# A change to a kernel

A Trainium2 kernel in raw Bass. Each change is traced through the code before it is run; then its result is given, and at the end why.

## The inputs

From the reference program:

~~~python
D_MODEL = 1024
BATCH = 1
SEQ = 512
DEPTH = 1
D_CONV = D_MODEL
CONV_WIDTH = 3
HEAD_DIM = 64
N_HEADS = D_MODEL // HEAD_DIM
N_KV_HEADS = N_HEADS // 8
GROUP = N_HEADS // N_KV_HEADS
WINDOW = 128
BLOCK = 128
N_BUCKETS = 32
MAX_DISTANCE = 128
D_FF = 4 * D_MODEL
EPS = 1e-6
NEG_INF = -1e30
Q_COLS = N_HEADS * HEAD_DIM
KV_COLS = N_KV_HEADS * HEAD_DIM
IN_COLS = 3 * D_CONV + Q_COLS + 2 * KV_COLS + 2 * D_MODEL
SPLITS = (D_CONV, 2 * D_CONV, 3 * D_CONV,
          3 * D_CONV + Q_COLS,
          3 * D_CONV + Q_COLS + KV_COLS,
          3 * D_CONV + Q_COLS + 2 * KV_COLS,
          3 * D_CONV + Q_COLS + 2 * KV_COLS + D_MODEL)
kernel_name = "hybrid_conv_swa_gated_block"
_drawn_inputs = setup_inputs
def setup_inputs(seed: int = 0) -> dict:
    key = jax.random.key(seed)
    ks = jax.random.split(key, 14)
    f32 = jnp.float32
    nrm = lambda k, shape, scale: jax.random.normal(k, shape, f32) * scale
    return {
        "x": nrm(ks[0], (BATCH, SEQ, D_MODEL), 1.0),
        "attn_norm_g": 1.0 + nrm(ks[1], (DEPTH, D_MODEL), 0.05),
        "w_in": nrm(ks[2], (DEPTH, D_MODEL, IN_COLS), D_MODEL ** -0.5),
        "conv_w": nrm(ks[3], (DEPTH, CONV_WIDTH, D_CONV), CONV_WIDTH ** -0.5),
        "w_conv_out": nrm(ks[4], (DEPTH, D_CONV, D_MODEL), D_CONV ** -0.5),
        "attn_sinks": nrm(ks[5], (DEPTH, N_HEADS), 0.5),
        "rel_bias": nrm(ks[6], (N_BUCKETS, N_HEADS), 0.5),
        "w_attn_out": nrm(ks[7], (DEPTH, Q_COLS, D_MODEL), Q_COLS ** -0.5),
        "w_o": nrm(ks[8], (DEPTH, D_MODEL, D_MODEL), D_MODEL ** -0.5),
        "mlp_norm_g": 1.0 + nrm(ks[9], (DEPTH, D_MODEL), 0.05),
        "w_up": nrm(ks[10], (DEPTH, D_MODEL, D_FF), D_MODEL ** -0.5),
        "w_down": nrm(ks[11], (DEPTH, D_FF, D_MODEL), D_FF ** -0.5),
        "final_norm_g": 1.0 + nrm(ks[12], (D_MODEL,), 0.05),
    }
def setup_inputs(seed=0):
    import zlib
    import numpy as np
    out = dict(_drawn_inputs(seed))
    spreads = {}
    factors = {'attn_sinks': 8.0}
    for name, (base, spread) in spreads.items():
        noise = np.random.default_rng([zlib.crc32(name.encode()), seed]).standard_normal(out[name].shape)
        drawn = base * np.exp(spread * noise) if base else spread * noise
        out[name] = __import__('jax').numpy.asarray(drawn.astype(out[name].dtype))
    for name, factor in factors.items():
        out[name] = (out[name] * factor).astype(out[name].dtype)
    return out
~~~

## The kernel

This version passes the check below. Parts that the changes do not touch are left out, as marked.

~~~python
from contextlib import ExitStack
import numpy as np
import concourse.bass as bass
from concourse import mybir
F32 = mybir.dt.float32
F32R = mybir.dt.float32r
ALU = mybir.AluOpType
ACT = mybir.ActivationFunctionType
P = 128
D = 1024
T = 512
KT = D // P
TB = T // P
HEADS, KV, HD = 16, 2, 64
# ... lines 15 to 18 left out
SCALE = HD ** -0.5
# ... lines 20 to 27 left out
STAGES = 12
# ... lines 29 to 82 left out
class Pass:
    def __init__(self, reg, first, end):
        self.reg, self.first, self.end = reg, first, end
def at(f, x, step, it):
    if isinstance(it, int):
        return f(x + step * it)
    v = [f(x + step * i) for i in range(it.first, it.end)]
    slope = v[1] - v[0]
    assert all(b - a == slope for a, b in zip(v, v[1:]))
    return it.reg * slope + (v[0] - slope * it.first)
def keys_of(n):
    return ((1,), P) if isinstance(n, int) and n == 0 else ((0, 1), 0)
def index(it):
    return it if isinstance(it, int) else it.reg
def first_of(it):
    return it if isinstance(it, int) else it.first
def build(nc, x, attn_norm_g, w_in, conv_w, w_conv_out, attn_sinks, rel_bias, w_attn_out, w_o,
          mlp_norm_g, w_up, w_down, final_norm_g, out):
    ctx = ExitStack()
    with ctx:
        base = -(-nc.sbuf_base // 64) * 64
        top = [base]
        def place(name, shape, dt=F32, offset=None):
            size = 4 * int(np.prod(shape[1:]))
            if offset is None:
                offset = top[0]
                top[0] = -(-(offset + size) // 64) * 64
            return nc.alloc_sbuf_tensor_at(name, shape, dt, offset=offset)
# ... lines 111 to 115 left out
        h = place("h", [P, 2, KT, T], F32R)
        qa_at = top[0]
        qa = place("qa", [P, KT, T])
        y = place("y", [P, KT, T])
        ao = place("ao", [P, 4, T], offset=qa_at + 4 * KT * T)
        one_at = top[0]
        bias = place("bias", [P, HEADS, 2 * P])
        qs = place("qs", [P, KT, 2, P], F32R)
        khi = place("khi", [P, KV, T], F32R)
        vnat = place("vnat", [P, TB, KV * HD])
        xn = place("xn", [P, TB, D], offset=one_at)
        mixed = place("mixed", [P, KT, T], offset=one_at)
        hid = place("hid", [P, KT, T], offset=one_at)
        res = place("res", [P, TB, D], offset=one_at + 4 * KT * T)
        top[0] = max(top[0], one_at + 4 * 2 * KT * T)
        two_at = top[0]
        klo = place("klo", [P, KV, T], F32R)
# ... lines 133 to 135 left out
        pv_low = place("pv_low", [HD, T])
        slot_at = [two_at + 2 * KT * T * i for i in range(3)]
        s_hi_tile = [place(f"s_hi_tile{i}", [P, 4, 2 * P], F32R, offset=o) for i, o in enumerate(slot_at)]
        s_lo_tile = [place(f"s_lo_tile{i}", [P, 4, 2 * P], F32R, offset=o + 2 * 4 * 4 * P) for i, o in enumerate(slot_at)]
        top[0] = max(top[0], two_at + 4 * 2 * KT * T)
        raw += [place(f"raw{i}", [P, 1024], offset=two_at + 6 * KT * T + 4 * 1024 * (i - 4)) for i in range(4, 6)]
        ta_at = top[0]
        ta = place("ta", [P, 2, T])
        tz_at = top[0]
        tz = place("tz", [P, 2, T + 2])
        ty_at = top[0]
        ty = place("ty", [P, 2, T])
        rbc = place("rbc", [P, TB, P], offset=ty_at + 4 * T)
        zc11, zc12, zc22 = (place(n, [P, 4, 2 * P], offset=o) for n, o in
                            (("zc11", ta_at), ("zc12", tz_at), ("zc22", ty_at)))
        b2_sum, b1_sum = (place(n, [P, 4, 2 * P], offset=two_at + 6 * KT * T + o) for n, o in
                          (("b2_sum", 0), ("b1_sum", KT * T)))
        m2_sum, m1_sum = (place(n, [P, 4, 2 * P], offset=o) for n, o in (("m2_sum", ta_at), ("m1_sum", tz_at)))
        gfin = place("gfin", [P, D], offset=ty_at)
# ... lines 155 to 160 left out
        home_raw = [place(f"home_raw{i}", [P, 2048], offset=o) for i, o in enumerate(home_at)]
        home_lo = [place(f"home_lo{i}", [P, 2048], F32R, offset=o) for i, o in enumerate(home_at)]
        high = [place(f"high{i}", [P, 2048], F32R, offset=o) for i, o in enumerate(high_at)]
        h2_at = [h_at, h_at + BUF, qa_at + 2 * BUF, qa_at + 3 * BUF, h_at + 2 * BUF, two[3], h_at + 3 * BUF]
        h2_hi = [place(f"h2_hi{i}", [P, 4, 2 * P], F32R, offset=o) for i, o in enumerate(h2_at)]
        h2_lo = [place(f"h2_lo{i}", [P, 4, 2 * P], F32R, offset=o + BUF // 2) for i, o in enumerate(h2_at)]
        h2_sum = [place(f"h2_sum{i}", [P, 4, 2 * P], offset=o + BUF // 2) for i, o in enumerate(h2_at)]
        h2_a11, h2_a12, h2_a21, h2_a22 = (place(n, [P, 4, 2 * P], offset=o) for n, o in (
            ("h2_a11", h2_at[M5]), ("h2_a12", h2_at[M3]), ("h2_a21", h2_at[M7]), ("h2_a22", h2_at[N4] + BUF // 2)))
        hs_at = [qa_at + 2 * BUF, qa_at + 3 * BUF, two[3], two_at + 4 * KV * T + 4 * 8 * 2 * P]
        hs_hi = [place(f"hs_hi{i}", [P, 4, 2 * P], F32R, offset=o) for i, o in enumerate(hs_at)]
        hs_lo = [place(f"hs_lo{i}", [P, 4, 2 * P], F32R, offset=o + BUF // 2) for i, o in enumerate(hs_at)]
        hs_sum = [place(f"hs_sum{i}", [P, 4, 2 * P], offset=o + BUF // 2) for i, o in enumerate(hs_at)]
        hs_part = place("hs_part", [P, 4, 2 * P], offset=hs_at[0])
        g_hi, g_lo = (place(n, [P, 4, 2 * P], F32R, offset=ring[2] + o) for n, o in (("g_hi", 0), ("g_lo", BUF // 2)))
        ident = place("ident", [P, P])
        pcol = place("pcol", [P, 5 * KT])
        rbt = place("rbt", [HEADS, BUCKETS])
        rrow_at = top[0]
        prow = place("prow", [5 * KT, P])
        ext = place("ext", [HEADS, 3 * P])
        rrow = place("rrow", [P, T], offset=rrow_at)
# ... lines 183 to 188 stand in the diff
        ss3 = place("ss3", [P, 2, TB])
        rms3 = place("rms3", [P, 3, TB])
        top_m = place("top_m", [P, 2, 4])
        neg_m = place("neg_m", [P, 2, 4])
        snk_d = place("snk_d", [P, 2, 4])
        den = place("den", [P, 2, 4])
        tot = place("tot", [P, 2, 4])
        rec = place("rec", [P, 2, 4])
        g1, g2 = 0, KT
        bias_rows = nc.dram_tensor("bias_rows", (HEADS, 3 * P), F32)
        h_sums = nc.dram_tensor("h_sums", (4, 2, P, 8 * P), F32)
        pair = [ctx.enter_context(nc.psum_tensor(f"pair{i}", [P, 2, T], F32)) for i in range(4)]
        bank = [pair[i // 2][:, i % 2, :] for i in range(8)]
        def region(s, i):
            chain, n2 = ((1, 0), (3, 1), (1, 0))[s] if s < 3 else (0, 1) if is_up(s) else (1, 3)
            return {N2: n2, M5: 2, M3: 2}.get(i, chain)
        B_SC, B_PT, B_PV, B_VT = 2, 4, 6, 7
        def sem(name):
            return ctx.enter_context(nc.semaphore(name))
        x_in = [sem(f"x_in{b}") for b in range(TB)]
        raw_in = [sem(f"raw_in{i}") for i in range(6)]
        rows_in, table_in, bias_out, bias_in, out_done = (
            sem(n) for n in ("rows_in", "table_in", "bias_out", "bias_in", "out_done"))
        res_in = [sem(f"res_in{i}") for i in range(2)]
        hi_ready, lo_ready = sem("hi_ready"), sem("lo_ready")
        half_ready = [sem(f"half_ready{j}") for j in range(2)]
# ... lines 215 to 221 stand in the diff
        qs_hi, qs_ready, vs_hi, vs_ready = sem("qs_hi"), sem("qs_ready"), sem("vs_hi"), sem("vs_ready")
        qk_ready, logits, shift_ready, exp_ready = (sem(n) for n in
                                                    ("qk_ready", "logits", "shift_ready", "exp_ready"))
        tot_ready, rec_ready, p_ready = sem("tot_ready"), sem("rec_ready"), sem("p_ready")
        t_ready, pt_hi, pt_ready, pv_ready, pv_out = (sem(n) for n in
                                                      ("t_ready", "pt_hi", "pt_ready", "pv_ready", "pv_out"))
        low_out = sem("low_out")
        mix_lo, mix_hi, ao_gated = sem("mix_lo"), sem("mix_hi"), sem("ao_gated")
        merge_step, tile_step = sem("merge_step"), [sem(f"tile_step{j}") for j in range(2)]
        gated, ao_copied, sga = sem("gated"), sem("ao_copied"), sem("sga")
        hs_step, hs_split, hs_ready, hs_out = (sem(n) for n in ("hs_step", "hs_split", "hs_ready", "hs_out"))
        hs_in = [sem(f"hs_in{i}") for i in range(4)]
        rt_ready, h2_raw = sem("rt_ready"), sem("h2_raw")
        h2_sums, h2_split, h2_ready = sem("h2_sums"), sem("h2_split"), sem("h2_ready")
        ss2_ready, rr2_step, rbc_ready = sem("ss2_ready"), sem("rr2_step"), sem("rbc_ready")
        rrow_t, rrow_ready = sem("rrow_t"), sem("rrow_ready")
        b11_in, b22_in = sem("b11_in"), sem("b22_in")
        b12_in, b21_in = sem("b12_in"), sem("b21_in")
        m_hi, m_lo, t_sum = sem("m_hi"), sem("m_lo"), sem("t_sum")
        t1_base, t1_in, t3_in = sem("t1_base"), sem("t1_in"), sem("t3_in")
        copied, summed, relu_done = sem("copied"), sem("summed"), sem("relu_done")
        squared, s_sum, s_hi, s_lo = sem("squared"), sem("s_sum"), sem("s_hi"), sem("s_lo")
        prod, drained, gfin_in = sem("prod"), sem("drained"), sem("gfin_in")
        passed = sem("passed")
        root_done, root3_part, root3_done = sem("root_done"), sem("root3_part"), sem("root3_done")
        ss3_ready, fin_step = sem("ss3_ready"), sem("fin_step")
        gained, gained_late = sem("gained"), sem("gained_late")
        out_early, out_late = [sem(f"out_early{b}") for b in range(TB)], sem("out_late")
        def wait(eng, s, value):
            if not isinstance(value, int) or value > 0:
                eng.wait_ge(s, value)
        def wait_apart(eng, s, value):
            wait(eng, s, value)
            if not isinstance(value, int):
# ... lines 256 to 261 stand in the diff
            eng.wait_ge(prod, 14 * s + 2 * i + 2)
        def wait_strip(eng, s):
            eng.wait_ge(half_ready[1], s + 1)
        def weights(s, kh, nh):
            if s < 4:
                w, row, col = (w_conv_out, w_attn_out, w_in, w_o)[s], 0, COL_GA if s == 2 else 0
            elif is_up(s):
                w, row, col = w_up, 0, D * (s // 2 - 2)
            else:
                w, row, col = w_down, KT * (s // 2 - 2), 0
            return w.rearrange("(k p) n -> p k n", p=P)[:, cols(row + 4 * kh, 4), col + 512 * nh:col + 512 * nh + 512]
        def home_rows(home):
            return home_raw[home][:, :].rearrange("p (k n) -> p k n", k=4)
# ... lines 275 to 302 left out
        def _(sp):
            def load_chunk(c, step, it, src):
                its = [it] if isinstance(it, int) else range(it.first, it.end)
# ... lines 306 to 316 left out
            for b in range(TB):
                sp.dma_start(xn[:, b, :], x[b * P:(b + 1) * P, :]).then_inc(x_in[b], 16)
# ... lines 319 to 325 left out
            sp.wait_ge(xt_ready, TB)
            band = bass.AP(bias_rows, 0, [[1, P], [3 * P, HEADS], [1, 2 * P]])
            sp.dma_start(bias[:, :, :], band).then_inc(bias_in, 16)
# ... lines 329 to 340 left out
            def load_sum(k):
                for part, t in enumerate(gate_part(HS[k])):
# ... lines 343 to 389 left out
            sp.dma_start(gfin[:, :], bass.AP(final_norm_g.tensor, 0, [[0, P], [1, D]])).then_inc(gfin_in, 16)
# ... lines 391 to 402 left out
        def _(pool):
            g = nc.gpsimd
            g.memset(ident[:, :], 0.0).then_inc(ident_step, 1)
            g.memset(eps[:, :], EPS).then_inc(ident_step, 1)
            pool.wait_ge(ident_step, 2)
            g.affine_select(out=ident[:, :], in_=ident[:, :], compare_op=ALU.not_equal, fill=1.0, base=0,
                            pattern=[[-1, P]], channel_multiplier=1).then_inc(ident_step, 1)
            pool.wait_ge(x_in[TB - 1], 16)
# ... lines 411 to 423 left out
            for k in range(4):
                pool.wait_ge(hs_ready, k + 1)
                for part, t in enumerate((hs_hi[k], hs_lo[k])):
                    pool.dma_start(h_sums[k, part, :, :], f32(t[:, :, :]).rearrange("p k n -> p (k n)")
                                   ).then_inc(hs_out, 16)
            for s in range(STAGES):
                pool.wait_ge(b12_in, 16 * (s + 1))
                pool.dma_start(home_rows(home_of(s, "T3")), weights(s, 1, 1), accum_op=ALU.add).then_inc(t3_in, 16)
# ... lines 432 to 437 left out
                pool.dma_start(home_rows(home_of(s, "T1")), weights(s, 0, 1), accum_op=ALU.add).then_inc(t1_in, 16)
            def gain(b):
# ... lines 440 to 442 left out
                g.tensor_tensor(r, r, gfin[:, 512 * ch:512 * ch + 512], ALU.mult).then_inc(gained, 1)
# ... lines 444 to 448 left out
        def _(pe):
            mm = nc.tensor.matmul
            def transposed_strip(s, step, it, t, tstep, rhs, hooks={}, k_wait=None,
                                 bank_wait=None, by_chunk=False, swapped=False):
                first = first_of(it)
                w = wgt[weight_slot(s + step * first)][:, :, :].rearrange("p c (k n) -> p c k n", k=KT)
# ... lines 455 to 457 left out
                for q, (j, e) in enumerate(quarters):
                    if e == 0 and t + tstep * first > 0:
                        who = FREES[KINDS[t - 1 + tstep * first]][j]
# ... lines 461 to 466 left out
                    for k in range(4 * e, 4 * e + 4):
# ... lines 468 to 471 left out
                        mm(bank[j][:, :], wh, rhs[:, 0, k, :], start=(k == 0), stop=False)
                        mm(bank[j][:, :], wh, rhs[:, 1, k, :], start=False, stop=False)
                        last = mm(bank[j][:, :], wl, rhs[:, 0, k, :], start=False, stop=(k == KT - 1))
# ... lines 475 to 478 left out
            def scores(n, qd):
# ... lines 480 to 485 left out
                for i in range(4):
                    head = 4 * qd + i
                    acc = bank[B_SC + i // 2][:, 256 * (i % 2) + lo:256 * (i % 2) + 256]
# ... lines 489 to 493 left out
            def transpose_probs(n, qd):
# ... lines 495 to 497 left out
                for kb in kbs:
                    for i in range(4):
                        c = 2 * (i % 2) + i // 2
                        last = nc.tensor.transpose(bank[B_PT + kb][:, c * P:(c + 1) * P],
                                                   pr[:, qd % 2, i, kb * P:(kb + 1) * P], ident[:, :])
                    last.then_inc(t_ready, 2 // len(kbs))
            def values(n, qd):
                wait(pe, pt_ready, 8 * n + (2 * qd + 2))
                if qd == 0:
                    wait(pe, vs_ready, n + 1)
                wait(pe, pv_out, 4 * n + qd)
                kg = qd // 2
                steps = [(kb, part) for kb in keys_of(n)[0] for part in range(2)]
                for e, (kb, part) in enumerate(steps):
                    last = mm(bank[B_PV][:, :], vs[:, kb, kg, :, :].rearrange("p a d -> p (a d)"), pt[:, part, kb, :],
# ... lines 513 to 519 stand in the diff
            pe.wait_ge(ident_step, 3)
            idle_transposes(28)
# ... lines 522 to 528 stand in the diff
                if b == 0:
                    pe.wait_ge(rows_in, 16 * 3)
                    nc.tensor.transpose(bank[KT - 1][:, T - 5 * KT:T], prow[:, :], ident[0:5 * KT, 0:5 * KT]
                                        ).then_inc(par_t, 1)
# ... lines 533 to 539 stand in the diff
                for b in range(TB):
                    last = nc.tensor.transpose(bank[B_VT][:, b * P:(b + 1) * P], ty[:, 1, b * P:(b + 1) * P],
                                               ident[:, :])
                last.then_inc(vt_done, 1)
            with pe.Fori(0, 2) as i:
                it = Pass(i, 0, 2)
                transposed_strip(S_Q, 2, it, 1, 2, h)
                transposed_strip(S_Q + 1, 2, it, 2, 2, h)
            value_transposes()
            def mixer_block(n, it, before):
                def on(f, m, qd):
                    return lambda: f(m, qd)
                prev = before is not None
                transposed_strip(S_MIX, 3, it, 5, 3, h, hooks={
                    1: [on(values, before, 2)] if prev else [],
                    2: [on(scores, n, 0)] + ([on(transpose_probs, before, 3)] if prev else [])})
                transposed_strip(S_MIX + 1, 3, it, 6, 3, h, hooks={
                    0: ([on(values, before, 3)] if prev else []) + [on(scores, n, 1)],
# ... lines 558 to 567 left out
            def conv_gate_strips(first):
                for n in (first, first + 1):
# ... lines 570 to 572 left out
            def residual_transposes(i, j, r):
                for k in range(4):
                    for b in range(2):
                        last = nc.tensor.transpose(four(r)[:, k, b * P:(b + 1) * P],
                                                   res[:, 2 * i + b, 512 * j + k * P:512 * j + (k + 1) * P], ident[:, :])
                last.then_inc(rt_ready, 1)
            def row_transposes():
                pe.wait_ge(rbc_ready, 1)
                pe.wait_ge(h2_raw, 12)
                for b in range(TB):
                    last = nc.tensor.transpose(bank[7][:, b * P:(b + 1) * P], rbc[:, b, :], ident[:, :])
# ... lines 584 to 589 left out
            def up_product(s, i, fresh, between=None):
# ... lines 591 to 598 left out
                for kind in range(3):
                    if kind == 0:
# ... lines 601 to 603 left out
                        elif s == 2 and i in HS:
                            pe.wait_ge(hs_in[HS.index(i)], 32)
# ... lines 606 to 624 left out
            def product(s, i, fresh, between=None):
# ... lines 626 to 631 left out
                for at_, (b, kind) in enumerate(order):
# ... lines 633 to 746 left out
        def _(act):
# ... lines 748 to 753 left out
            def hi_chunks(s, step=0, it=0, chunks=(0, 1)):
                s1 = s + step * first_of(it)
                for e in chunks:
                    c, c1 = 2 * s + e, 2 * s1 + e
                    wait(act, raw_in[raw_slot(c1)], at(lambda v: 16 * raw_uses(v), c, 2 * step, it))
                    if e == 0:
                        slot_free(s - 2, step, it)
                    a(wgt[weight_slot(s1)][:, 0, 1024 * e:1024 * e + 1024], raw[raw_slot(c1)][:, :],
                      ACT.Copy).then_inc(hi_ready, 1)
            act.dma_start(prow[0:KT, :], attn_norm_g.rearrange("a (k p) -> (a k) p", p=P)).then_inc(rows_in, 16)
            act.dma_start(prow[KT:2 * KT, :], mlp_norm_g.rearrange("a (k p) -> (a k) p", p=P)).then_inc(rows_in, 16)
            act.dma_start(prow[2 * KT:5 * KT, :], conv_w.rearrange("a t (k p) -> (a t k) p", p=P)).then_inc(rows_in, 16)
            act.wait_ge(ident_step, 2)
# ... lines 767 to 783 stand in the diff
            act.wait_ge(half_ready[1], 1)
            for kg in range(KV):
                for up in range(2):
                    a(khi[HD * up:HD * up + HD, kg, :], bank[1][HD * kg:HD * kg + HD, :], ACT.Copy,
                      scale=SCALE).then_inc(k_hi, 1)
            def sum_high(k):
                act.wait_ge(hs_step, (3, 5, 7, 9)[k])
                a(hs_hi[k][:, :, :], hs_sum[k][:, :, :], ACT.Copy).then_inc(hs_split, 1)
            for m in range(4):
                hi_chunks(S_Q + 1 + m)
                if m:
                    sum_high(m - 1)
                act.wait_ge(half_ready[0], 2 + m)
                a(qa[:, 2 * m, :], bank[0][:, :], ACT.Copy).then_inc(free_act[0], 1)
            sum_high(3)
            def stage_queries(n):
                wait(act, qk_ready, 4 * n)
                act.wait_ge(free_dve[1], frees("D", 1, S_MIX - 1))
                act.wait_ge(free_act[0], frees("A", 0, S_MIX - 1))
                for par in range(2):
                    half = slice(HD * par, HD * par + HD)
                    a(qs[half, :, par, ::-1], qa[half, :, cols(n * P, P)], ACT.Copy).then_inc(qs_hi, 1)
            def stage_values(n):
# ... lines 807 to 811 left out
                a(vs[:, kbs[0]:2, :, 0, :], vnat[:, blocks, :].rearrange("p b (g d) -> p b g d", g=KV),
                  ACT.Copy).then_inc(vs_hi, 1)
            def exponentials(n, qd):
                wait(act, shift_ready, 4 * n + (qd + 1))
                _, lo = keys_of(n)
                for i in range(4):
                    v = pr[:, qd % 2, i, lo:2 * P]
                    a(v, v, ACT.Exp, bias=neg_m[:, qd % 2, i:i + 1], accum_out=den[:, qd % 2, i:i + 1])
                a(snk_d[:, qd % 2, :], snk_d[:, qd % 2, :], ACT.Exp).then_inc(exp_ready, 1)
            def probs_hi(n, qd):
                wait(act, pv_ready, 4 * n + qd)
                kbs, _ = keys_of(n)
                for kb in kbs:
                    wait(act, t_ready, 8 * n + (2 * qd + kb + 1))
                    a(pt[:, 0, kb, :], bank[B_PT + kb][:, :], ACT.Copy).then_inc(pt_hi, 2 // len(kbs))
            def lo_share(n, qd):
                wait(act, pv_ready, 4 * n + (qd + 1))
                a(pv_low[:, :], bank[B_PV][HD:2 * HD, :], ACT.Copy).then_inc(low_out, 1)
            def mixer_block(n, it, before):
                if before is not None:
                    probs_hi(before, 2)
                stage_queries(n)
                hi_chunks(S_MIX + 1, 3, it)
                if before is not None:
                    lo_share(before, 2)
                for j in range(2):
                    act.wait_ge(half_ready[j], at(lambda v: v + 1, 5, 3, it))
                    a(ta[:, j, :], bank[j][:, :], ACT.Copy).then_inc(free_act[j], 1)
                    if j == 0 and before is not None:
                        probs_hi(before, 3)
                hi_chunks(S_MIX + 2, 3, it)
                if before is not None:
                    lo_share(before, 3)
# ... lines 845 to 847 left out
                if before is None:
# ... lines 849 to 859 left out
            def conv_gate_of(n, j):
# ... lines 861 to 865 left out
                dst = mixed[:, 2 * n + j, :] if n < 2 else ta[:, j, :]
                a(dst, bank[j][:, :], ACT.Sigmoid).then_inc(free_act[j], 1)
            def attn_gate_of(at_):
                if at_ < 3:
                    act.wait_ge(summed, 7 + at_)
                    z = (zc11, zc22, zc12)[at_]
# ... lines 872 to 876 left out
            def high_part(s, i):
                n, name = unit(s, i), MOVING[i]
                if name in ("T2", "T4"):
                    act.wait_ge(t_sum, 2 * s + ("T2", "T4").index(name) + 1)
# ... lines 881 to 889 left out
                a(high[n % 2][:, :], home_raw[home_of(s, name)][:, :], ACT.Copy).then_inc(m_hi, 1)
            def s_high(s, i):
                at_ = part_no(s, i)
                if i in (M1, N2, N4):
                    if s == 0:
                        for j in range(2):
                            act.wait_ge(free_dve[j], frees("D", j, S_OUT - 1))
# ... lines 897 to 904 left out
                else:
                    act.wait_ge(s_sum, 4 * PARTED.index(s) + {M7: 1, M6: 2, M5: 3, M3: 4}[i])
# ... lines 907 to 910 left out
                else:
                    wait_used(act, PARTED[(at_ - 3) // 7], (at_ - 3) % 7)
                a(s_hi_tile[slot_of(s, i)][:, :, :], part_source(s, i)[:, :, :], ACT.Copy).then_inc(s_hi, 1)
            def copy_out(s, dst, i, scale=1.0):
                act.wait_ge(prod, 14 * s + 2 * i + 2)
                if s == 0:
                    act.wait_ge(conv1, 6 * TB)
                    for j in range(2):
                        act.wait_ge(free_dve[j], frees("D", j, S_OUT - 1))
# ... lines 920 to 923 left out
                a(dst[:, :, :], four(region(s, i))[:, :, :], ACT.Copy, scale=scale).then_inc(copied, 1)
# ... lines 925 to 970 left out
            a(ao_corner(1, 0), four(region(1, N4))[:, :, :], ACT.Copy).then_inc(ao_copied, 1)
# ... lines 972 to 996 left out
            def raw_corner(at_, dst, j, r):
                act.wait_ge(rt_ready, at_ + 1)
                for k in range(4):
                    a(dst[:, k, :], four(r)[:, k, :], ACT.Copy,
                      scale=pcol[:, g2 + 4 * j + k:g2 + 4 * j + k + 1]).then_inc(h2_raw, 1)
            def h2_high(i):
# ... lines 1003 to 1009 left out
                a(h2_hi[i][:, :, :], src[:, :, :], ACT.Copy).then_inc(h2_split, 1)
            def square_part(n, b, ch, ready):
                act.wait_ge(drained, ready)
                wait(act, ss2_ready, n)
                a(ty[:, 0, :], res[:, b, 512 * ch:512 * ch + 512], ACT.Square,
                  accum_out=ss2[:, ch, b:b + 1]).then_inc(ss2_ready, 1)
            def square(s, at_):
                src, i, j = ((zc11, 0, 0), (zc22, 1, 1), (zc12, 0, 1), (zc11, 1, 0))[at_]
                act.wait_ge(relu_done, 4 * ((s - 4) // 2) + at_ + 1)
                if at_ == 0:
                    act.wait_ge(s_lo, part_no(s - 1, N4) + 1)
                a(a_part(s, i, j), src[:, :, :], ACT.Square).then_inc(squared, 1)
            def sum_squares(b, ch, part):
                a(tz[:, 0, 0:512], res[:, b, 512 * ch:512 * ch + 512], ACT.Square,
                  accum_out=ss3[:, part, b:b + 1]).then_inc(ss3_ready, 1)
# ... lines 1025 to 1048 left out
            for s in range(4, STAGES, 2):
                first = s == 4
                high_part(s, N2)
                if first:
# ... lines 1053 to 1056 left out
                if first:
                    h2_high(M6)
                copy_out(s, zc11, M1)
                if first:
# ... lines 1061 to 1064 left out
                if first:
                    act.wait_ge(rr2_step, 1)
                    a(rr2[:, 0, :], ss2[:, 2, :], ACT.Sqrt, bias=eps[:, :], scale=1.0 / D).then_inc(rr2_step, 1)
                if first:
# ... lines 1069 to 1073 left out
                if first:
                    act.wait_ge(rrow_t, 1)
                    a(rrow[:, :], bank[7], ACT.Copy).then_inc(rrow_ready, 1)
# ... lines 1077 to 1108 left out
            a(rms3[:, 0, :], ss3[:, 0, :], ACT.Identity, bias=eps[:, :], scale=1.0 / D).then_inc(root3_part, 1)
            act.wait_ge(root3_part, 1)
            def root_of(b):
# ... lines 1112 to 1115 left out
                a(rms3[:, 1, b:b + 1], ss3[:, 1, b:b + 1], ACT.Sqrt, bias=rms3[:, 0, b:b + 1],
                  scale=1.0 / D).then_inc(root3_done, 1)
            def scale_early(b):
# ... lines 1119 to 1124 left out
                a(res[:, b, 512 * ch:512 * ch + 512], res[:, b, 512 * ch:512 * ch + 512], ACT.Copy,
                  scale=rms3[:, 2, b:b + 1]).then_inc(out_early[b], 1)
# ... lines 1127 to 1131 left out
            root_of(3)
            scale_early(3)
            act.wait_ge(out_early[3], 1)
            act.dma_start(out[3 * P:TB * P, 512:D], res[:, 3, 512:D]).then_inc(out_done, 16)
        @block.vector
        def _(dve):
            v = nc.vector
            def lo_chunks(s, step=0, it=0, chunks=(0, 1)):
                s1 = s + step * first_of(it)
                for e in chunks:
                    wait(dve, hi_ready, at(lambda w: 2 * w + e + 1, s, step, it))
                    w = wgt[weight_slot(s1)]
# ... lines 1144 to 1149 stand in the diff
                v.tensor_scalar(xn[:, b, :], xn[:, b, :], rms[:, 1, b:b + 1], None, ALU.mult).then_inc(xn_ready, 1)
                if b == 0:
# ... lines 1152 to 1163 stand in the diff
                dve.wait_ge(k_hi, 2 * kg + 2)
                for up in range(2):
                    i = v.scalar_tensor_tensor(out=klo[HD * up:HD * up + HD, kg, :], in0=bank[1][src, :],
                                               scalar=SCALE, in1=f32(khi[src, kg, :]), op0=ALU.mult,
                                               op1=ALU.subtract)
            i.then_inc(free_dve[1], 1)
            def h_part(part, i, j):
                return f32(four_of(h[:, part, :, :], i, j))
            def step_done(n):
                dve.wait_ge(hs_step, n)
            def h_s3():
                v.tensor_tensor(hs_part[:, :, :], h_part(0, 0, 0), h_part(0, 1, 0), ALU.subtract).then_inc(hs_step, 1)
                v.tensor_tensor(hs_sum[0][:, :, :], h_part(1, 0, 0), h_part(1, 1, 0), ALU.subtract).then_inc(hs_step, 1)
                step_done(2)
                v.tensor_tensor(hs_sum[0][:, :, :], hs_part[:, :, :], hs_sum[0][:, :, :], ALU.add).then_inc(hs_step, 1)
            def h_s2():
                step_done(3)
                v.scalar_tensor_tensor(out=hs_sum[1][:, :, :], in0=h_part(0, 1, 1), scalar=-1.0, in1=hs_sum[0][:, :, :],
                                       op0=ALU.mult, op1=ALU.subtract).then_inc(hs_step, 1)
                step_done(4)
                v.tensor_tensor(hs_sum[1][:, :, :], hs_sum[1][:, :, :], h_part(1, 1, 1), ALU.subtract).then_inc(hs_step, 1)
            def h_s1():
                step_done(5)
                v.tensor_tensor(hs_sum[2][:, :, :], h_part(0, 0, 0), hs_sum[1][:, :, :], ALU.add).then_inc(hs_step, 1)
                step_done(6)
                v.tensor_tensor(hs_sum[2][:, :, :], hs_sum[2][:, :, :], h_part(1, 0, 0), ALU.add).then_inc(hs_step, 1)
            def h_s4():
                step_done(5)
                v.tensor_tensor(hs_sum[3][:, :, :], h_part(0, 0, 1), hs_sum[1][:, :, :], ALU.add).then_inc(hs_step, 1)
                step_done(8)
                v.tensor_tensor(hs_sum[3][:, :, :], hs_sum[3][:, :, :], h_part(1, 0, 1), ALU.add).then_inc(hs_step, 1)
            def sum_low(k):
                dve.wait_ge(hs_split, k + 1)
                v.tensor_tensor(hs_lo[k][:, :, :], hs_sum[k][:, :, :], f32(hs_hi[k][:, :, :]), ALU.subtract
                                ).then_inc(hs_ready, 1)
            def query_tile(m):
                dve.wait_ge(half_ready[1], 2 + m)
                v.tensor_copy(qa[:, 2 * m + 1, :], bank[1][:, :]).then_inc(free_dve[1], 1)
# ... lines 1202 to 1218 left out
            v.tensor_copy(vnat[:, :, :], bank[B_VT][:, :].rearrange("p (b n) -> p b n", b=TB)).then_inc(v_ready, 1)
            def stage_queries(n):
                for par in range(2):
                    half, other = slice(HD * par, HD * par + HD), slice(HD - HD * par, 2 * HD - HD * par)
                    wait(dve, qs_hi, 2 * n + (par + 1))
                    v.tensor_tensor(qs[other, :, par, ::-1], qa[half, :, cols(n * P, P)], f32(qs[half, :, par, ::-1]),
                                    ALU.subtract).then_inc(qs_ready, 1)
            def stage_values(n):
                wait(dve, vs_hi, n + 1)
                for kb in keys_of(n)[0]:
                    i = v.tensor_tensor(vs[:, kb, :, 1, :],
                                        vnat[:, cols(n + kb - 1, 1), :].rearrange("p b (g d) -> p (b g) d", g=KV),
                                        f32(vs[:, kb, :, 0, :]), ALU.subtract)
                i.then_inc(vs_ready, 1)
            def add_bias(n, qd):
                wait_apart(dve, qk_ready, 4 * n + (qd + 1))
                _, lo = keys_of(n)
                for i in range(4):
                    head = 4 * qd + i
                    i_ = v.tensor_tensor_reduce(
                        out=pr[:, qd % 2, i, lo:2 * P],
                        in0=bank[B_SC + i // 2][:, 256 * (i % 2) + lo:256 * (i % 2) + 256],
                        in1=bias[:, head, lo:2 * P], scale=1.0, scalar=sink[:, head:head + 1], op0=ALU.add,
                        op1=ALU.max, accum_out=top_m[:, qd % 2, i:i + 1])
                i_.then_inc(logits, 1)
                wait(dve, logits, 4 * n + (qd + 1))
                v.tensor_scalar(neg_m[:, qd % 2, :], top_m[:, qd % 2, :], -1.0, None, ALU.mult)
                v.tensor_tensor(snk_d[:, qd % 2, :], sink[:, 4 * qd:4 * qd + 4], top_m[:, qd % 2, :],
                                ALU.subtract).then_inc(shift_ready, 1)
            def normalise(n, qd):
                s = qd % 2
                wait(dve, exp_ready, 4 * n + (qd + 1))
                v.tensor_tensor(tot[:, s, :], den[:, s, :], snk_d[:, s, :], ALU.add).then_inc(tot_ready, 1)
# ... lines 1252 to 1255 left out
                for i in range(4):
                    w = pr[:, s, i, lo:2 * P]
                    i_ = v.tensor_scalar(w, w, rec[:, s, i:i + 1], None, ALU.mult)
                i_.then_inc(p_ready, 1)
            def probs_lo(n, qd):
                kbs, _ = keys_of(n)
                for kb in kbs:
                    wait(dve, pt_hi, 8 * n + (2 * qd + kb + 1))
                    v.tensor_tensor(pt[:, 1, kb, :], bank[B_PT + kb][:, :], f32(pt[:, 0, kb, :]),
                                    ALU.subtract).then_inc(pt_ready, 2 // len(kbs))
# ... lines 1266 to 1272 left out
            def conv(n, it, j):
                dve.wait_ge(half_ready[j], at(lambda w: w + 1, 6, 3, it))
                dve.wait_ge(free_act[j], at(lambda w: frees("A", j, w), 5, 3, it))
                v.tensor_tensor(tz[:, j, 2:T + 2], bank[j][:, :], ta[:, j, :], ALU.mult).then_inc(free_dve[j], 1)
                dve.wait_ge(free_dve[j], at(lambda w: frees("D", j, w), 6, 3, it))
                def tap(i):
                    return pcol[:, cols(n * 2 + (j + (2 + i) * KT), 1)]
                v.tensor_scalar(ty[:, j, :], tz[:, j, 2:T + 2], tap(2), None, ALU.mult).then_inc(conv1, 1)
                for i in (1, 0):
                    dve.wait_ge(conv1, n * 6 + (3 * j + 2 - i))
                    v.scalar_tensor_tensor(out=ty[:, j, :], in0=tz[:, j, i:T + i], scalar=tap(i), in1=ty[:, j, :],
                                           op0=ALU.mult, op1=ALU.add).then_inc(conv1, 1)
            def conv_gate(n, it, j):
                dve.wait_ge(half_ready[j], at(lambda w: w + 1, 7, 3, it))
                wait(dve, conv1, n * 6 + (3 * j + 3))
                v.tensor_tensor(y[:, cols(n * 2 + j, 1), :], bank[j][:, :].rearrange("p (a n) -> p a n", a=1),
                                ty[:, j:j + 1, :], ALU.mult).then_inc(free_dve[j], 1)
            def mixer_block(n, it, before):
                first = before is None
# ... lines 1292 to 1327 left out
            def sum_t2(s):
# ... lines 1329 to 1335 left out
                v.tensor_tensor(t2, b11, t3, ALU.add).then_inc(t_sum, 1)
            def sum_t4(s):
# ... lines 1338 to 1348 left out
                v.tensor_tensor(t4, b21, t2, ALU.add).then_inc(t_sum, 1)
            def low_part(s, i):
                n, home = unit(s, i), home_of(s, MOVING[i])
                dve.wait_ge(m_hi, n + 1)
                v.tensor_tensor(home_lo[home][:, :], home_raw[home][:, :], f32(high[n % 2][:, :]),
                                ALU.subtract).then_inc(m_lo, 1)
            def s_low(s, i):
                slot = slot_of(s, i)
                dve.wait_ge(s_hi, part_no(s, i) + 1)
                v.tensor_tensor(s_lo_tile[slot][:, :, :], part_source(s, i)[:, :, :], f32(s_hi_tile[slot][:, :, :]),
                                ALU.subtract).then_inc(s_lo, 1)
            def s3(s):
                if s == 0:
                    for j in range(2):
                        dve.wait_ge(free_dve[j], frees("D", j, S_OUT - 1))
# ... lines 1364 to 1369 left out
                v.tensor_tensor(a_part(s, 1, 0), a_part(s, 0, 0), a_part(s, 1, 0), ALU.subtract).then_inc(s_sum, 1)
            def s2(s):
                dve.wait_ge(s_sum, 4 * PARTED.index(s) + 1)
                if s == 3:
                    dve.wait_ge(mix_hi, 4)
                v.scalar_tensor_tensor(out=sum_of(s, 2)[:, :, :], in0=a_part(s, 1, 1), scalar=-1.0, in1=a_part(s, 1, 0),
                                       op0=ALU.mult, op1=ALU.subtract).then_inc(s_sum, 1)
            def s1(s):
                dve.wait_ge(s_sum, 4 * PARTED.index(s) + 2)
                if s == 1:
                    dve.wait_ge(s_lo, part_no(0, M5) + 1)
                v.tensor_tensor(sum_of(s, 1)[:, :, :], a_part(s, 0, 0), sum_of(s, 2)[:, :, :], ALU.add).then_inc(s_sum, 1)
            def s4(s):
                dve.wait_ge(s_sum, 4 * PARTED.index(s) + 3)
                dve.wait_ge(s_lo, part_no(s, N2) + 1)
                v.tensor_tensor(a_part(s, 0, 1), a_part(s, 0, 1), sum_of(s, 2)[:, :, :], ALU.add).then_inc(s_sum, 1)
# ... lines 1386 to 1389 left out
            def drain_n4(s, b):
                before = drained_before(s) + 6 + b + (1 if s == STAGES - 1 else 0)
                dve.wait_ge(prod, 14 * s + 2 * N4 + b + 1)
                dve.wait_ge(drained, before)
                r = res[:, 2 + b, 0:512]
                v.tensor_tensor(r, r, pair[region(s, N4)][:, b, :], ALU.add).then_inc(drained, 1)
            def drain_last_m3(b):
# ... lines 1397 to 1400 left out
                v.tensor_tensor(r, r, pair[region(s, M3)][:, b, :], ALU.add).then_inc(drained, 1)
            def h2_low(i):
                src = {M1: h2_a11, N2: h2_a12, N4: h2_a22}.get(i, h2_sum[i])
                dve.wait_ge(h2_split, i + 1)
                v.tensor_tensor(h2_lo[i][:, :, :], src[:, :, :], f32(h2_hi[i][:, :, :]), ALU.subtract).then_inc(h2_ready, 1)
            def h2_s3_s2():
                dve.wait_ge(h2_raw, 16)
                v.tensor_tensor(h2_sum[M7][:, :, :], h2_a11[:, :, :], h2_a21[:, :, :], ALU.subtract).then_inc(h2_sums, 1)
                dve.wait_ge(h2_sums, 1)
                v.scalar_tensor_tensor(out=h2_sum[M6][:, :, :], in0=h2_a22[:, :, :], scalar=-1.0, in1=h2_sum[M7][:, :, :],
                                       op0=ALU.mult, op1=ALU.subtract).then_inc(h2_sums, 1)
            def h2_s1_s4():
                dve.wait_ge(h2_sums, 2)
                v.tensor_tensor(h2_sum[M5][:, :, :], h2_a11[:, :, :], h2_sum[M6][:, :, :], ALU.add).then_inc(h2_sums, 1)
                v.tensor_tensor(h2_sum[M3][:, :, :], h2_a12[:, :, :], h2_sum[M6][:, :, :], ALU.add).then_inc(h2_sums, 1)
            def token_sums():
                dve.wait_ge(ss2_ready, 2 * TB)
                v.tensor_tensor(ss2[:, 2, :], ss2[:, 0, :], ss2[:, 1, :], ALU.add).then_inc(rr2_step, 1)
# ... lines 1419 to 1431 left out
            def sum_c11(s):
                dve.wait_ge(copied, 3 * up_no(s) + 1)
                dve.wait_ge(prod, 14 * s + 2 * N2 + 2)
                v.tensor_tensor(summed_to(s, zc11, 0, 0, M5)[:, :, :], zc11[:, :, :], four(region(s, N2)),
                                ALU.add).then_inc(summed, 1)
            def sum_c22(s):
                dve.wait_ge(copied, 3 * up_no(s) + 3)
                dve.wait_ge(prod, 14 * s + 2 * M7 + 2)
                v.tensor_tensor(summed_to(s, zc22, 1, 1, N4)[:, :, :], zc22[:, :, :], four(region(s, M7)),
                                ALU.subtract).then_inc(summed, 1)
            def sum_c12(s):
                dve.wait_ge(prod, 14 * s + 2 * M3 + 2)
                v.tensor_tensor(summed_to(s, zc12, 0, 1, M3)[:, :, :], zc12[:, :, :], four(region(s, M3)),
                                ALU.add).then_inc(summed, 1)
            def gate_conv(at_):
# ... lines 1447 to 1455 left out
                v.tensor_tensor(u, u, src[:, :, :], ALU.mult).then_inc(gated, 1)
            def merge(at_):
                dve.wait_ge(sga, 1 if at_ == 0 else 4)
                dve.wait_ge(summed, 4) if at_ == 0 else dve.wait_ge(ao_copied, 1)
                v.tensor_tensor(zc11[:, :, :], zc11[:, :, :], ao_corner(at_, 0), ALU.mult).then_inc(merge_step, 1)
                dve.wait_ge(merge_step, at_ + 1)
                dve.wait_ge(gated, 2)
                u = four_of(mixed, at_, 0)
                v.tensor_tensor(u, u, zc11[:, :, :], ALU.add).then_inc(mix_lo, 1)
            def gate_attn(at_):
                z, i = ((zc22, 1), (zc12, 0))[at_]
                dve.wait_ge(sga, at_ + 2)
                dve.wait_ge(summed, at_ + 5)
                u = four_of(mixed, i, 1)
                v.tensor_tensor(u, u, z[:, :, :], ALU.mult).then_inc(ao_gated, 1)
            def merge_tile(n, j):
                k = 2 * n + j
                dve.wait_ge(free_act[j], frees("A", j, S_OUT + n))
                v.tensor_tensor(ty[:, j, :], y[:, k, :], ta[:, j, :], ALU.mult).then_inc(tile_step[j], 1)
                dve.wait_ge(tile_step[j], n - 1)
                dve.wait_ge(ao_gated, 2)
                v.tensor_tensor(mixed[:, k, :], mixed[:, k, :], ty[:, j, :], ALU.add).then_inc(mix_hi, 1)
            def relu(s, at_):
                z, src, i = ((zc11, zc11, 0), (zc22, zc22, 1), (zc12, zc12, 0), (zc11, four(region(s, N4)), 1))[at_]
                if at_ < 3:
                    dve.wait_ge(summed, 3 * up_no(s) + at_ + 1)
# ... lines 1482 to 1485 left out
                v.scalar_tensor_tensor(out=z[:, :, :], in0=src[:, :, :], scalar=0.0, in1=factors, op0=ALU.max,
                                       op1=ALU.mult).then_inc(relu_done, 1)
# ... lines 1488 to 1571 left out
            drain(3, 0, 0, 0, M1, ALU.add)
# ... lines 1573 to 1577 left out
            drain(3, 1, 0, 0, N2, ALU.add)
            low_part(3, M5)
            s_low(3, M7)
            drain(3, 2, 0, 1, M6, ALU.subtract)
            low_part(3, M7)
            dve.wait_ge(res_in[1], 16)
            drain(3, 3, 1, 1, M5, ALU.add)
# ... lines 1585 to 1587 left out
            drain(3, 4, 1, 1, M7, ALU.subtract)
# ... lines 1589 to 1591 left out
            drain(3, 5, 0, 1, M3, ALU.add)
# ... lines 1593 to 1619 left out
            def gain(b):
# ... lines 1621 to 1623 left out
                v.tensor_tensor(r, r, gfin[:, 512 * ch:512 * ch + 512], ALU.mult).then_inc(gained_late, 1)
            def scale_late(b):
# ... lines 1626 to 1628 left out
                v.scalar_tensor_tensor(out=r, in0=r, scalar=rms3[:, 2, b:b + 1], in1=gfin[:, 512 * ch:512 * ch + 512],
                                       op0=ALU.mult, op1=ALU.mult).then_inc(out_late, 1)
            for s in range(4, STAGES, 2):
                last = s + 2 > STAGES - 1
                if s > 4:
                    drain(s - 1, 5, 1, 0, N4, ALU.add)
# ... lines 1635 to 1655 left out
                drain(s + 1, 0, 0, 0, M1, ALU.add)
# ... lines 1657 to 1659 left out
                if last:
                    drain(s + 1, 1, 0, 0, N2, ALU.add)
# ... lines 1662 to 1665 left out
                drain(s + 1, 1 + more, 0, 1, M6, ALU.subtract)
                s_low(s + 1, M7)
                low_part(s + 1, M7)
                drain(s + 1, 2 + more, 1, 1, M5, ALU.add)
                s_low(s + 1, M3)
                low_part(s + 1, M3)
                drain(s + 1, 3 + more, 1, 1, M7, ALU.subtract)
# ... lines 1673 to 1678 left out
                else:
                    sum_t2(s + 2)
                    drain(s + 1, 4 + more, 0, 1, M3, ALU.add)
# ... lines 1682 to 1695 left out
            v.tensor_scalar(res[:, 2, 512:D], res[:, 2, 512:D], rms3[:, 2, 2:3], None, ALU.mult).then_inc(out_early[2], 1)
# ... lines 1697 to 1715 left out
~~~

## The check

Each version is built for the chip and then run in the instruction-level simulator with its race detector on. The run must end, and the outputs must be finite and agree with the reference within bounds. A version can fail by a data race, a semaphore race, a deadlock, NaN or inf, wrong values, a read of memory that it has not written, or a refusal by the build. The simulator fills memory that was never written with NaN and refuses most reads of bytes that still belong to an earlier tile.

## Change 1, to the kernel above

~~~diff
--- before.py
+++ after.py
@@ -183,6 +183,7 @@
         sink = place("sink", [P, HEADS])
         eps = place("eps", [P, 1])
         ssq = place("ssq", [P, TB])
+        ssq_half = place("ssq_half", [P, 1])
         rms = place("rms", [P, 2, TB])
         ss2 = place("ss2", [P, 3, TB])
         rr2 = place("rr2", [P, 2, TB])
@@ -215,7 +216,7 @@
         free_act = [sem(f"free_act{j}") for j in range(2)]
         free_dve = [sem(f"free_dve{j}") for j in range(2)]
         ident_step, zeroed, ext_step = sem("ident_step"), sem("zeroed"), sem("ext_step")
-        par_t, par_ready = sem("par_t"), sem("par_ready")
+        par_t, par_ready, half_sq = sem("par_t"), sem("par_ready"), sem("half_sq")
         sq_done, rms_step, xn_ready, xt_ready = sem("sq_done"), sem("rms_step"), sem("xn_ready"), sem("xt_ready")
         h_hi, h_ready = sem("h_hi"), sem("h_ready")
         k_hi, vt_done, v_ready, conv1 = sem("k_hi"), sem("vt_done"), sem("v_ready"), sem("conv1")
@@ -256,6 +257,8 @@
                 eng.sem_inc(passed, 1)
         def f32(ap):
             return ap.bitcast(F32)
+        def x_half(k, i):
+            return bank[k // 2 + 4 * i][:, k % 2 * 2 * P:k % 2 * 2 * P + 2 * P]
         def cols(start, size):
             return bass.ds(start, size)
         def wait_used(eng, s, i):
@@ -513,7 +516,7 @@
                               start=(e == 0), stop=(e == len(steps) - 1))
                 last.then_inc(pv_ready, 1)
             def x_transpose(b, k):
-                return nc.tensor.transpose(bank[k][:, b * P:(b + 1) * P], xn[:, b, k * P:(k + 1) * P], ident[:, :])
+                return nc.tensor.transpose(x_half(k, b // 2)[:, b % 2 * P:b % 2 * P + P], xn[:, b, k * P:(k + 1) * P], ident[:, :])
             def idle_transposes(n):
                 for _ in range(n):
                     nc.tensor.transpose(bank[KT - 2][:, 3 * P:T], ident[:, :], ident[:, :])
@@ -522,7 +525,7 @@
             for b in range(TB):
                 pe.wait_ge(xn_ready, b + 1)
                 for k in range(KT):
-                    if b == 1 and k == KT - 1:
+                    if b == 2 and k == KT - 2:
                         pe.wait_ge(par_ready, 1)
                     last = x_transpose(b, k)
                 last.then_inc(xt_ready, 1)
@@ -533,7 +536,7 @@
                 if b < TB - 1:
                     idle_transposes(4)
             def first_tile(k):
-                pe.wait_ge(h_ready, k + 1)
+                pe.wait_ge(h_ready, 3 if k == 0 else 2 * k + 2)
             transposed_strip(S_KV, 0, 0, 0, 0, h, k_wait=first_tile, by_chunk=True, swapped=True)
             def value_transposes():
                 pe.wait_ge(free_act[0], 1)
@@ -767,17 +770,30 @@
             a(rms[:, 0, 0:1], eps[:, :], ACT.Sqrt)
             for b in range(TB):
                 act.wait_ge(x_in[b], 16)
-                a(ta[:, :, :].rearrange("p a n -> p (a n)"), xn[:, b, :], ACT.Square,
+                n = D if b < TB - 1 else T
+                a(ta[:, :, :].rearrange("p a n -> p (a n)")[:, 0:n], xn[:, b, 0:n], ACT.Square,
                   accum_out=ssq[:, b:b + 1]).then_inc(sq_done, 1)
                 act.wait_ge(sq_done, b + 1)
-                a(rms[:, 0, b:b + 1], ssq[:, b:b + 1], ACT.Sqrt, bias=eps[:, :], scale=1.0 / D).then_inc(root_done, 1)
+                if b == TB - 1:
+                    act.wait_ge(half_sq, 1)
+                a(rms[:, 0, b:b + 1], ssq[:, b:b + 1], ACT.Sqrt, bias=eps[:, :] if b < TB - 1 else ssq_half[:, :],
+                  scale=1.0 / D).then_inc(root_done, 1)
             hi_chunks(S_KV, chunks=(0,))
+            def input_high(k, i):
+                a(h[:, 0, k, 2 * P * i:2 * P * i + 2 * P], x_half(k, i), ACT.Copy,
+                  scale=pcol[:, g1 + k:g1 + k + 1]).then_inc(h_hi, 1)
             act.wait_ge(par_ready, 1)
+            act.wait_ge(xt_ready, 2)
+            for k in range(2):
+                input_high(k, 0)
             act.wait_ge(xt_ready, TB)
-            for k in range(KT):
+            for k in range(2):
+                input_high(k, 1)
+            for k in range(2, KT):
                 if k == KT // 2:
                     hi_chunks(S_KV, chunks=(1,))
-                a(h[:, 0, k, :], bank[k][:, :], ACT.Copy, scale=pcol[:, g1 + k:g1 + k + 1]).then_inc(h_hi, 1)
+                for i in range(2):
+                    input_high(k, i)
             hi_chunks(S_Q)
             act.wait_ge(half_ready[0], 1)
             a(ty[:, 1, :], bank[0][:, :], ACT.Copy).then_inc(free_act[0], 1)
@@ -1144,6 +1160,11 @@
                     v.tensor_tensor(w[:, 1, 1024 * e:1024 * e + 1024], raw[raw_slot(2 * s1 + e)][:, :],
                                     f32(w[:, 0, 1024 * e:1024 * e + 1024]), ALU.subtract).then_inc(lo_ready, 1)
             for b in range(TB):
+                if b == TB - 1:
+                    dve.wait_ge(x_in[b], 16)
+                    v.tensor_tensor_reduce(out=ty[:, 0, :], in0=xn[:, b, T:D], in1=xn[:, b, T:D], scale=1.0 / D,
+                                           scalar=eps[:, :], op0=ALU.mult, op1=ALU.add, accum_out=ssq_half[:, :]
+                                           ).then_inc(half_sq, 1)
                 dve.wait_ge(root_done, b + 1)
                 v.reciprocal(rms[:, 1, b:b + 1], rms[:, 0, b:b + 1]).then_inc(rms_step, 1)
                 dve.wait_ge(rms_step, b + 1)
@@ -1152,12 +1173,18 @@
                     dve.wait_ge(par_t, 1)
                     v.tensor_copy(pcol[:, :], bank[KT - 1][:, T - 5 * KT:T]).then_inc(par_ready, 1)
             lo_chunks(S_KV, chunks=(0,))
-            for k in range(KT):
+            def input_low(at_, k, i):
+                c = slice(2 * P * i, 2 * P * i + 2 * P)
+                dve.wait_ge(h_hi, at_ + 1)
+                v.scalar_tensor_tensor(out=h[:, 1, k, c], in0=x_half(k, i), scalar=pcol[:, g1 + k:g1 + k + 1],
+                                       in1=f32(h[:, 0, k, c]), op0=ALU.mult, op1=ALU.subtract).then_inc(h_ready, 1)
+            for at_ in range(4):
+                input_low(at_, at_ % 2, at_ // 2)
+            for k in range(2, KT):
                 if k == KT // 2:
                     lo_chunks(S_KV, chunks=(1,))
-                dve.wait_ge(h_hi, k + 1)
-                v.scalar_tensor_tensor(out=h[:, 1, k, :], in0=bank[k][:, :], scalar=pcol[:, g1 + k:g1 + k + 1],
-                                       in1=f32(h[:, 0, k, :]), op0=ALU.mult, op1=ALU.subtract).then_inc(h_ready, 1)
+                for i in range(2):
+                    input_low(2 * k + i, k, i)
             lo_chunks(S_Q)
             for kg in range(KV):
                 src = slice(HD * kg, HD * kg + HD)
~~~

### Trace

1. The hunks, in order.
 - `ssq_half` [P,1] is added in SBUF (64 bytes after rounding).
 - Semaphore `half_sq` is added.
 - `x_half(k, i)` maps half i of tile k to bank `k // 2 + 4 * i`, columns 256·(k%2) to +256.
 - `x_transpose` writes there, and the PE wait on `par_ready` moves to b=2, k=6.
 - `first_tile` waits for `h_ready` 3 when k=0, else 2k+2.
 - Scalar: the last Square covers 512 columns, and the last Sqrt takes `ssq_half` as bias.
 - Scalar: `input_high` works per half, with a first wait of `xt_ready` 2.
 - Vector: a `tensor_tensor_reduce` fills `ssq_half`, and `input_low` works per half.

2. Does `ssq_half` hold the right number? It is eps plus the sum of x²/1024 over columns 512 to 1023. This follows the form of `add_bias`, where `scalar` seeds the reduction `op1`. The Sqrt then takes ssq/1024 + ssq_half, with ssq over columns 0 to 511. The total is mean square plus eps, counted once.

3. Who writes `ssq_half` and `eps` before their reads? `act.wait_ge(half_sq, 1)` stands before the Sqrt for b=3. `eps` comes from Pool. Vector reaches b=3 only after `root_done` 3, and Scalar had waited `ident_step` 2 before any root, so that chain orders the eps read. `xn[:, 3]` is guarded by `dve.wait_ge(x_in[b], 16)`.

4. Can the two engines block each other? Scalar at b=3 needs `half_sq`. Vector's reduce needs `x_in[3]` and its own trips 0 to 2, which need `root_done` 1 to 3 and, once, `par_t`. PE raises `par_t` after `xn_ready` 1 and the row loads. None of these needs `root_done` 4, so there is no cycle.

5. Is the scratch output `ty[:, 0, :]` free? Scalar's Squares write `ta`, and Scalar's next write of `ty` is `ty[:, 1, :]`. The next printed Vector write of that half is in `conv`, behind strips that depend on h. The in-place scale of `xn[:, 3]` follows `root_done` 4, which follows both the Square (`sq_done`) and `half_sq`. The operands are all SBUF fp32 at partition 0, with a [P,1] scalar; nothing there is illegal by what is printed.

6. Transpose placement.
 - b=0, k=0 goes to bank 0 columns 0–127; b=1, k=0 to columns 128–255; b=0, k=1 to 256–383.
 - b=2, k=7 goes to bank 7 columns 256–383; b=3, k=7 to 384–511.
 - Blocks 0 and 1 fill banks 0–3, and blocks 2 and 3 fill banks 4–7; all eight are filled without overlap.
 - The parameter transpose uses bank 7 columns 472–511. The first x write into bank 7 is now b=2, k=6, exactly where `par_ready` is waited, so both the overwrite and the bank sharing with Vector's `pcol` copy are closed.

7. Idle transposes write bank 6 columns 384–511, which is x_half(5,1) block b=3. They run for the last time after b=2, and b=3, k=5 then overwrites on the same engine. Matmuls complete in program order, so the final data stands.

8. Does Scalar read a bank that PE is writing? After `xt_ready` 2, the halves (0,0) and (1,0) lie in bank 0, while PE works in banks 4–7. Halves with i=1 are read only after `xt_ready` 4. PE and the readers are apart.

9. The counts of `h_hi` and `h_ready`. Scalar's order is (0,0),(1,0),(0,1),(1,1),(2,0),(2,1) to (7,1). Vector's at_ 0–3 give k=at_%2, i=at_//2, the same order, and 2k+i gives 4,5 for k=2 and 14,15 for k=7. Tile 0 is complete at 3, tile 1 at 4, tile 2 at 6, tile 7 at 16. `first_tile` matches all of them.

10. PE's first matmul overwrites bank 0 at `h_ready` 3. Vector has by then finished (0,0) and (1,0), and Scalar's reads precede through `h_hi`. The remaining halves (0,1) and (1,1) sit in bank 4. Bank 1 holds (2,0) and (3,0). The quarter order is on unprinted lines; if bank 0's first quarter comes first, it has passed k=3 and so `h_ready` 8, past at_ 6, before bank 1 is written. `value_transposes` writes bank 6 after the strip has passed `h_ready` 16.

11. Do Scalar and Vector meet in one bank? Vector reads bank 0 columns 0–255 after `h_hi` 1, while Scalar may read bank 0 columns 256–511 for (1,0). The same occurs in bank 4, and possibly in banks 1 and 5 if Vector lags by two halves. No line orders these pairs. The Trainium skill's PSUM page says that two engines' reads in one bank and quadrant collide on the chip, disjoint columns included. Formerly each tile had its own bank, so this is a new exposure. It stays open on silicon. As memory accesses they are two reads of disjoint columns: no value depends on their order, and no write is involved.

12. Later readers of h: PE has waited `h_ready` 16 in the first strip, and `half_ready[1]` carries that on through `k_hi` to Vector. `klo` and `query_tile` sit behind it. Any unprinted wait on `h_ready` cannot be judged.

13. Weighing: values, counts, write ordering and liveness close. The riskiest new access is PE's overwrite of bank 0, closed by `pe.wait_ge(h_ready, 3 if k == 0 else 2 * k + 2)`. The read-against-read sharing of banks 0 and 4 is the one open point. If the check treats concurrent reads of a bank as a conflict, failure B would come first. A race between accesses ordinarily needs a write, and every write-read pair here is ordered, so the forecast leans to a pass with clear doubt.

Verdict before the run: it passes the check (chance of passing: 62 in 100).

### Result

The version failed with a data race.

~~~text
PsumBankConflict: PSUM bank conflict (core 0): DVE READ(pair0) and the earlier Activation READ(pair0) both use PSUM bank 0, partitions 0-31, and nothing orders them: the earlier instruction is Activation instruction #15 and engine DVE is only synchronized with Activation instructions through #14.
Prior Instruction I-5236 : ACT Activation out=[dt.float32r@h_57_set+512:[[8192, 128], [1, 256]]] in=[dt.float32@pair0_set+256:[[1024, 128], [1, 256]], 0, dt.float32@pcol_163_set+1:[[40, 128], [1, 1]], 0] func=ActivationFunctionType.Copy  update:S[h_hi]++1
Current Instruction I-6217 : DVE TensorScalarPtr wait:S[h_hi]>=1 out=[dt.float32r@h_57_set+4096:[[8192, 128], [1, 256]]] in=[dt.float32@pair0_set:[[1024, 128], [1, 256]], dt.float32@pcol_163_set:[[40, 128], [1, 1]], dt.float32@h_57_set:[[8192, 128], [1, 256]]] op0=AluOpType.mult reverse0=False op1=AluOpType.subtract reverse1=False apply_transpose=False is_tensor_scalar_addr=False is_scalar_tensor_tensor=True is_tensor_tensor_scan=False negate_second_output=False  update:S[h_ready]++1
~~~

## Trying a fix

Step 11 found it: I-5236 is Scalar's (1,0), `pair0_set+256`; I-6217 is Vector's (0,0), waiting only `h_hi` 1, hence Activation through #14. Each Vector read must wait for Scalar's last read of its bank, also in banks 1 to 7; the indices supply this without moving data.

~~~diff
--- before.py
+++ after.py
@@ -1180,10 +1180,10 @@
                                        in1=f32(h[:, 0, k, c]), op0=ALU.mult, op1=ALU.subtract).then_inc(h_ready, 1)
             for at_ in range(4):
-                input_low(at_, at_ % 2, at_ // 2)
+                input_low(at_ | 1, at_ % 2, at_ // 2)
             for k in range(2, KT):
                 if k == KT // 2:
                     lo_chunks(S_KV, chunks=(1,))
                 for i in range(2):
-                    input_low(2 * k + i, k, i)
+                    input_low(2 * (k | 1) + i, k, i)
             lo_chunks(S_Q)
             for kg in range(KV):
~~~

Vector now waits for `h_hi` 2, 2, 4, 4, then 7, 8, 7, 8 up to 15, 16, 15, 16, so both Scalar reads of a bank precede either Vector read. Scalar's 16 increments wait on no `h_ready`, so no printed cycle arises. The order of `h_ready` and the thresholds in `first_tile` are unchanged. Left-out waits and the new reduction's later numerical result remain risks, but a pass is likely. Chance of passing: 83 in 100.

The patched version passed the check.

The pass confirms the waits: Vector reads the tile halves in a bank only after Scalar has read both, in all eight banks, so the patch cures the fault; it was not run on a chip. That each Vector read "must wait" is too strong: if Scalar's (1,0) waited for `h_ready` 1, the reported pair would be ordered too. Because of Scalar's order, (2,0) also waits for (2,1) in bank 5, which the fault did not need. The early start on the first halves stays.

## Why change 1 failed

The rule is in the message and on the Trainium skill's PSUM page: two engines in one bank and quadrant need an order, reads included, whatever the columns. Before the change each k had its own `bank[k]`, so Scalar's next read was elsewhere. A chip would be harmed when the reads overlap: the page measures `PSUM_COLLISION` and wrong data for ScalarE and VectorE reads. This kernel on a chip: not run.

The trace in hindsight. Step 11 found the pair and the rule, then set them aside: "no value depends on their order, and no write is involved". That no write is involved is true but excuses nothing. That "no value depends on their order" holds for either order but not for an overlap, which nothing prevented: the page it cited says colliding readers mostly get wrong data. It assumed that the check's race needs a write; the message reports two reads. Step 13 repeated the error with "a race between accesses ordinarily needs a write" and turned a certain lack of order into "clear doubt". Its "one open point", banks 0 and 4, was also too narrow, and it called PE's overwrite of bank 0 the riskiest new access although that one was ordered.

Step 11 listed too few later banks as well: the same unordered sharing held in banks 2, 3, 6 and 7 for tiles 4 to 7, and the patched version orders those too. The counts in steps 6, 7 and 9 and the `h_ready` counts in step 10 recompute correctly. Step 10 is wrong that `value_transposes` writes bank 6: `B_SC, B_PT, B_PV, B_VT = 2, 4, 6, 7` makes it bank 7, and since the strip has passed `h_ready` 16 its conclusion still holds.

To carry over. When a change brings accesses of two engines among PE, Scalar and Vector into one PSUM bank, check that waits order every pair of accesses from different engines in one bank and quadrant, whichever engine goes first; disjoint columns and the absence of a write excuse nothing.
